# A change to a kernel

A Trainium2 kernel in raw Bass. Each change is traced through the code before it is run; then its result is given, and at the end why.

## The inputs

From the reference program:

~~~python
D_MODEL = 2048
BATCH = 1
SEQ = 256
DEPTH = 2
DEC_BATCH = 8
DEC_SEQ = 4
PAST_LEN = 2048
PAGE_SIZE = 128
N_MIXERS = 2
HEAD_SIZE = 64
N_HEADS = D_MODEL // HEAD_SIZE
DECAY_LORA = max(32, int(round(D_MODEL ** 0.5 * 1.8 / 32)) * 32)
AAA_LORA = max(32, int(round(D_MODEL ** 0.5 * 1.8 / 32)) * 32)
MV_LORA = max(32, int(round(D_MODEL ** 0.5 * 1.3 / 32)) * 32)
GATE_LORA = max(32, int(round(D_MODEL ** 0.8 * 0.6 / 32)) * 32)
GN_EPS = 64e-5
LN_EPS = 1e-5
POOL_WINDOWS = (2, 4, 8, 16)
POOL_GROUPS = len(POOL_WINDOWS)
POOL_GROUP_WIDTH = D_MODEL // POOL_GROUPS
POOL_BUF = max(POOL_WINDOWS) - 1
D_FF = int(math.ceil(8 * D_MODEL / 3 / 256)) * 256
ALPHA = (2 * DEPTH) ** 0.25
BETA = (8 * DEPTH) ** -0.25
N_RWKV = (DEPTH + N_MIXERS - 1) // N_MIXERS
N_POOL = DEPTH // N_MIXERS
kernel_name = "rwkv7_pool_interleaved_deepnorm_step"
_drawn_inputs = setup_inputs
def setup_inputs(seed: int = 0) -> dict:
    key = jax.random.key(seed)
    ks = iter(jax.random.split(key, 40))
    nrm = lambda shape, s: jax.random.normal(next(ks), shape, jnp.float32) * s
    D, H, N = D_MODEL, N_HEADS, HEAD_SIZE
    G, W = POOL_GROUPS, POOL_GROUP_WIDTH
    nv = max(N_RWKV - 1, 1)
    return {
        "x_prompt": nrm((BATCH, SEQ, D), 1.0),
        "x_sample": nrm((DEC_BATCH, DEC_SEQ, D), 1.0),
        "state_wkv": nrm((N_RWKV, DEC_BATCH, H, N, N), 0.3),
        "state_shift": nrm((N_RWKV, DEC_BATCH, D), 1.0),
        "state_pool": nrm((N_POOL, DEC_BATCH, POOL_BUF, D), 1.0),
        "ln_g": 1.0 + nrm((DEPTH, 2, D), 0.05),
        "ln_b": nrm((DEPTH, 2, D), 0.02),
        "rw_mu": jax.random.uniform(next(ks), (N_RWKV, 6, D), jnp.float32),
        "rw_wr": nrm((N_RWKV, D, D), D ** -0.5),
        "rw_wk": nrm((N_RWKV, D, D), D ** -0.5),
        "rw_wv": nrm((N_RWKV, D, D), D ** -0.5),
        "rw_wo": nrm((N_RWKV, D, D), D ** -0.5 * BETA),
        "rw_w0": jax.random.uniform(next(ks), (N_RWKV, D), jnp.float32, -3.0, 1.0),
        "rw_w1": nrm((N_RWKV, D, DECAY_LORA), D ** -0.5),
        "rw_w2": nrm((N_RWKV, DECAY_LORA, D), 0.1 * DECAY_LORA ** -0.5),
        "rw_a0": nrm((N_RWKV, D), 0.1),
        "rw_a1": nrm((N_RWKV, D, AAA_LORA), D ** -0.5),
        "rw_a2": nrm((N_RWKV, AAA_LORA, D), 0.3 * AAA_LORA ** -0.5),
        "rw_v0": nrm((nv, D), 0.1),
        "rw_v1": nrm((nv, D, MV_LORA), D ** -0.5),
        "rw_v2": nrm((nv, MV_LORA, D), 0.3 * MV_LORA ** -0.5),
        "rw_g1": nrm((N_RWKV, D, GATE_LORA), D ** -0.5),
        "rw_g2": nrm((N_RWKV, GATE_LORA, D), GATE_LORA ** -0.5),
        "rw_kk": 0.85 + nrm((N_RWKV, D), 0.05),
        "rw_ka": 1.0 + nrm((N_RWKV, D), 0.05),
        "rw_rk": nrm((N_RWKV, H, N), 0.1),
        "rw_gn_g": 1.0 + nrm((N_RWKV, D), 0.05),
        "rw_gn_b": nrm((N_RWKV, D), 0.02),
        "pool_w": nrm((N_POOL, G, W, W), W ** -0.5 * BETA),
        "pool_scale": 1.0 + nrm((N_POOL, D), 0.1),
        "ffn_w_in": nrm((DEPTH, D, 2 * D_FF), D ** -0.5),
        "ffn_w_down": nrm((DEPTH, D_FF, D), D_FF ** -0.5 * BETA),
    }
def setup_inputs(seed=0):
    import zlib
    import numpy as np
    out = dict(_drawn_inputs(seed))
    spreads = {}
    factors = {'rw_w1': 5.821, 'rw_w2': 5.273, 'rw_kk': 12.206, 'rw_gn_g': 5.953, 'rw_gn_b': 21.806}
    for name, (base, spread) in spreads.items():
        noise = np.random.default_rng([zlib.crc32(name.encode()), seed]).standard_normal(out[name].shape)
        drawn = base * np.exp(spread * noise) if base else spread * noise
        out[name] = jnp.asarray(drawn.astype(out[name].dtype))
    for name, factor in factors.items():
        out[name] = (out[name] * factor).astype(out[name].dtype)
    return out
~~~

## The kernel

This version passes the check below. Parts that the changes do not touch are left out, as marked.

~~~python
from contextlib import ExitStack
import numpy as np
import concourse.bass as bass
from concourse import mybir
F32 = mybir.dt.float32
F32R = mybir.dt.float32r
ACT = mybir.ActivationFunctionType
ALU = mybir.AluOpType
D = 2048
SEQ = 256
NSEQ, NSTEP = 8, 4
NS = NSEQ * NSTEP
T = SEQ + NS
HN = 64
H = D // HN
FF = 5632
P = 128
KC = D // P
# ... lines 19 to 28 left out
CH = 64
SLAB = dict(first=4, ffn0=24, pool=176, ffn1=180)
OUT = dict(first=0, o=20, ffn0=36, pool=156, ffn1=172)
FFN_SLABS, FFN_OUTS = 76, 60
# ... lines 33 to 41 left out
GATE, EARLY = 2, 3
UNITS = [("gate", u, 0) for u in range(6)] + [("early", m, a) for m in range(KC) for a in range(EARLY)]
UNITS += [("gate", u, 0) for u in (6, 7)] + [("late", m, 0) for m in range(KC)]
AHEAD, SLOTS = 3, 6
MU_ROW = dict(r=0, w=1, k=2, v=3, a=4, g=5)
PCOL = dict(w0=96, a0=112, k_k=128, k_a=144, r_k=160, gn_g=176, gn_b=192, scale=208, ln_g=256, ln_b=320)
def shape_constants():
# ... lines 49 to 62 left out
    half = lambda m: np.tile(m, (2, 1))
# ... lines 64 to 69 left out
    inv = np.ones((4, 16), np.float32)
    for g in range(4):
        w = 2 << g
        inv[g] = w / np.minimum(w, np.arange(16) + 1).astype(np.float32)
# ... lines 74 to 79 left out
    inv = np.concatenate([np.tile(inv.reshape(1, 64), (P, 1)), sel.reshape(P, 128)], 1)
    return perm, wkv, inv.astype(np.float32)
NW = P + 8 * CH + 64 + 8 + T + 1
class Chain:
    def __init__(self, eng, sem, per=0):
        self.eng, self.sem, self.per, self.i, self.n = eng, sem, per, 0, 0
    def turn(self, i):
# ... lines 87 to 92 left out
def build(nc, x_prompt, x_sample, state_wkv, state_shift, state_pool, ln_g, ln_b, rw_mu, rw_wr, rw_wk, rw_wv,
# ... lines 94 to 97 left out
    with ctx:
# ... lines 99 to 116 left out
        OMU = at("OMU", [P, 96], F32, after("PAR"))
        CP = at("CP", [P, 4 * P], F32, after("OMU"))
# ... lines 119 to 121 left out
        MH = [None, None]
        ML = [None, None]
        MH[0] = at("MH0", [P, KC, T], F32R, after("LHL"))
        ML[0] = at("ML0", [P, KC, T], F32R, after("MH0"))
        MH[1] = at("MH1", [P, KC, T], F32R, after("ML0"))
        ML[1] = at("ML1", [P, KC, T], F32R, after("MH1"))
        R = at("R", [P, KC, T], F32, after("ML1"))
        XX = at("XX", [P, KC, T], F32, after("R"))
        assert base + after("XX") <= nc.sbuf_usable_end, (base, after("XX"), nc.sbuf_usable_end)
        PR, PH, PL = [], [], []
# ... lines 132 to 156 left out
        TILES = dict(
            UT=[P, 2 * NS], K=[P, T], V=[P, T], SG=[P, T], A=[P, T], KK=[P, T], RKP=[P, T], BON=[P, T],
            S0N=[P, 4, P], S0T=[P, NSEQ, HN],
            AR=[P, 2, T], BK=[P, 2 * T],
            CS=[P, T], CSX=[P, T], PC=[P, T],
            TOK=[P, 2, 4, P], TS=[P, 3, HN],
# ... lines 163 to 169 stand in the diff
            pass
        pairs = []
        for b in range(2):
# ... lines 173 to 205 left out
        PS = [ctx.enter_context(nc.psum_tensor(f"PS{i}", [P, 512], F32)) for i in range(8)]
# ... lines 207 to 227 left out
        D0, D1 = PS[6], PS[7]
        def one(t, c):
            return t[:, bass.ds(c, 1), :].rearrange("p a t -> p (a t)")
        def chunk(z, i):
            return 2 * i + z.b
        def par(name, c):
            return PAR[:, bass.ds(PCOL[name] + c, 1)]
# ... lines 235 to 262 left out
        pc_used = sem("pc_used")
# ... lines 264 to 275 left out
        act_self = sem("act_self")
        hid_self = sem("hid_self")
        stores = sem("stores")
# ... lines 279 to 293 stand in the diff
                self.sem, self.steps, self.n, self.at = sem(f"{name}_pair{b}"), steps, len(steps), 0
            def done(self, ins, step):
                assert self.steps[self.at % self.n] == step, (step, self.steps[self.at % self.n])
                self.at += 1
                ins.then_inc(self.sem, 1)
# ... lines 299 to 301 left out
        for b, z in enumerate(pairs):
            z.pe, z.dve, z.act = Steps("pe", PE_STEPS, b), Steps("dve", DVE_STEPS, b), Steps("act", ACT_STEPS, b)
            z.npe, z.ndve, z.nact = (Steps("norm_" + n, steps, b) for n, steps in NORM_STEPS.items())
            z.dpe, z.ddve, z.dact = (Steps("dense_" + n, DENSE_STEPS[n], b) for n in ("pe", "dve", "act"))
            z.s0in, z.stored, z.store_done = sem(f"s0in{b}"), sem(f"stored{b}"), sem(f"store_done{b}")
        xkept = sem("xkept")
        xback = sem("xback")
# ... lines 309 to 326 stand in the diff
            for letter in order:
                if letter == "U":
# ... lines 329 to 364 left out
        ln = {n: sem("ln_" + n) for n in ("x", "mean", "cen", "sq", "var", "sd", "rstd", "scaled", "done", "lo", "sum", "pairs")}
        HALVED = {0: 0, 2: KC}
        st = {n: sem("st_" + n) for n in ("x", "c", "cm", "fix", "shift", "sq", "tree", "all", "mean", "off", "cen", "d2", "var",
# ... lines 368 to 381 left out
        def _(sp):
            sp.dma_start(CP[:, :], c_perm).then_inc(const_in, 16)
# ... lines 384 to 406 left out
            def fetch(p):
                for j in range(PIECES):
                    slot = j % 3
                    sp.wait_ge(pc_lo, p * PIECES + (j + 1))
                    cs = bass.ds(p * P, P)
# ... lines 412 to 429 left out
            for e, (kind, m, a) in enumerate(UNITS):
# ... lines 431 to 433 left out
                else:
                    k0 = a if kind == "early" else EARLY
# ... lines 436 to 463 left out
            for q in range(4):
                cs = slice(q * 512, (q + 1) * 512)
# ... lines 466 to 572 left out
        def _(pe):
            def three(out, wh, wl, xh, xl, first, last):
                pe.matmul(out, wh, xh, start=first, stop=False)
                pe.matmul(out, wh, xl, start=False, stop=False)
                return pe.matmul(out, wl, xh, start=False, stop=last)
# ... lines 578 to 623 left out
            hr = [slice(0, HN), slice(HN, P)]
            def flat(t):
                return t.rearrange("p a b -> p (a b)")
            def await_step(steps, step, i, turn=0):
                value = steps.value(step, i, turn)
                if not isinstance(i, int):
                    value = pe.to_reg(value)
                    pe.wait_ge(const_in, 16)
                pe.wait_ge(steps.sem, value)
            def pair(z, p, i, part, done):
                PA, PB, PC = z.B
                blocks = [(t, h, r) for t in range(2) for h in range(2) for r in range(2)]
                def norm(step):
                    if done is None:
                        return
# ... lines 639 to 644 stand in the diff
                        z.npe.done(pe.matmul(PC[:, 0:T], HEADAVG, z.YT, start=True, stop=True), "var")
                if part == DENSE:
                    def ready(steps, step, turn=0):
                        await_step(steps, step, i, turn)
                    def arrived(j):
                        pe.wait_ge(pc_lo, p * PIECES + (j + 4))
                    other = pairs[1 - z.b]
                    ago = z.b - 1
                    def columns(bank, j, k0, xh, xl):
                        arrived(j)
                        slot = j % 3
                        for k in range(4):
# ... lines 657 to 681 stand in the diff
                        yield
                    yield
                    return
                if part == NORM:
# ... lines 686 to 699 left out
                def per_head(bank, col, lhs, rhs):
                    for q in hr:
                        x = rhs(q)
                        n = x.shape[1] * (x.shape[2] if len(x.shape) > 2 else 1)
                        ins = pe.matmul(bank[q, col:col + n], lhs(q), x, start=True, stop=True)
                    return ins
                if part == FRONT:
# ... lines 707 to 712 stand in the diff
                    yield
                    norm("var")
                    yield
                    await_step(z.ndve, "cen", i, -1)
                    await_step(z.nact, "var", i, -1)
                    await_step(z.act, "s0t", i)
                    await_step(z.dact, "v", i)
                    await_step(z.dve, "feats", i)
                    feats = [z.AR[:, 0, :], z.BF[:, :], z.BK[:, z.KF_AT:2 * T], z.V]
# ... lines 722 to 731 left out
                    await_step(z.act, "tok", i)
# ... lines 733 to 742 left out
                for lv in LEVELS[part]:
                    await_step(z.dve, f"turn{lv - 1}" if lv else "turn", i)
# ... lines 745 to 750 left out
                    if lv == 2:
                        await_step(z.act, "qt", i)
                        for b in range(NSEQ):
                            for h in range(2):
                                ins = pe.matmul(PA[hr[h], 320 + b * 8:320 + (b + 1) * 8], z.S0T[hr[h], b, :], z.WR[hr[h], b, :],
# ... lines 756 to 761 stand in the diff
                    if lv == 4:
                        await_step(z.dve, "snw2", i)
                        for b in range(4):
                            ins = pe.transpose(PA[:, b * P:(b + 1) * P], z.UVX[:, 2 * b:2 * b + 2, :], IDN)
                    z.pe.done(ins, f"x{lv}")
                    yield
                    if lv == 0:
                        await_step(z.dve, "masks", i)
                    await_step(z.dve, f"x{lv}", i)
                    ins = blockwise(PB, 0, lambda q, u: z.XL[q, u, :], lambda q, u: z.TT[q, 1, u, :])
                    if lv == 0:
                        ins = per_head(PB, 256, lambda q: z.XL[q, 4, :], lambda q: z.TT[q, 1, 4, :])
                    if lv == 1:
# ... lines 775 to 781 stand in the diff
                    yield
                if part == FRONT:
                    return
                await_step(z.act, "mv", i)
# ... lines 786 to 795 left out
                col = lambda t, r: slice(t * P + r * CH, t * P + (r + 1) * CH)
                def state(c):
                    t, rr = c // 2, hr[c % 2]
# ... lines 799 to 805 left out
                for t in range(2):
                    for h in range(2):
                        pe.matmul(PA[hr[h], t * P:(t + 1) * P], z.TOK[:, t, 3, hr[h]], z.KR[:, t, h, :], start=t == 0,
                                  stop=False)
                yield
                for c in range(1, 4):
# ... lines 812 to 834 stand in the diff
            weave("D" * PHASES[DENSE], pair, (0, 0, DENSE))
            pe.wait_ge(wkv_const, 16)
            def units():
                bank = [D0, D1]
                n = 0
                def take_output(n):
                    if n < 2:
                        pe.wait_ge(pairs[1].dact.sem, pairs[1].dact.value("v", KC // 2 - 1))
                    else:
                        pe.wait_ge(*evicted(n - 2))
                for e, (kind, m, a) in enumerate(UNITS):
                    pe.wait_ge(pc_lo, 3 + ALL + e + 1)
                    slot = e % SLOTS
                    if kind == "gate":
                        for c in range(2):
                            take_output(n)
                            for k in range(2):
                                cs = slice((2 * k + c) * P, (2 * k + c + 1) * P)
# ... lines 853 to 857 left out
                        ins.then_inc(pc_used, 1)
# ... lines 859 to 861 left out
                    k0 = 4 * (EARLY if kind == "late" else a)
                    if first:
                        take_output(n)
                    pe.wait_ge(ygl_ready, k0 + 4)
# ... lines 866 to 868 left out
                    ins.then_inc(pc_used, 1)
# ... lines 870 to 876 left out
            def layer_norm(k):
                if k == 2:
                    mean_of(range(13, KC))
                else:
                    pe.wait_ge(ln["x"], KC)
                    pe.matmul(PS[4][:, 0:T], AVG, SUM[:, :], start=True, stop=True).then_inc(ln["mean"], 1)
                for q in range(3):
                    if q < 2:
                        pe.wait_ge(ln["sq"], 4 * (k // 2) + q + 1)
# ... lines 886 to 889 left out
                ins.then_inc(ln["var"], 1)
# ... lines 891 to 908 left out
            def ffn(layer, lnk):
                for g in range(2):
                    s0 = SLAB[f"ffn{layer}"] + g * FFN_SLABS
# ... lines 912 to 945 left out
                    def outputs(i, js):
                        for j in js:
# ... lines 948 to 951 left out
                            for k in range(HH2):
                                kk = (j % 2) * HH2 + k
# ... lines 954 to 1017 left out
        def _(act):
# ... lines 1019 to 1041 left out
            def low_rank(j, n, rows, f):
                act.wait_ge(slab_used, SLAB["first"] + 2 + n + 1)
                if j >= 2:
                    act.wait_ge(lhl_ready, j - 1)
                act.activation(R[0:rows, 14 + j % 2, :], PS[n % 4][0:rows, 0:T], f).then_inc(lh_ready, 1)
                act.wait_ge(lh_ready, j + 1)
                act.activation(LHH[0:rows, j, :], R[0:rows, 14 + j % 2, :], ACT.Copy).then_inc(lhh_ready, 1)
            def last_mix(c):
                if c % 4 == 0:
                    act.wait_ge(*place_given("v", c))
                act.activation(MIXV[:, c, :], X[:, c, 1:T + 1], ACT.Copy,
                               scale=OMU[:, MU_ROW["v"] * KC + c:MU_ROW["v"] * KC + c + 1]).then_inc(tm_ready, 1)
# ... lines 1054 to 1059 left out
            for n, name in enumerate(FIRST):
# ... lines 1061 to 1069 left out
                else:
# ... lines 1071 to 1079 left out
                    act.activation(R[:, c, :], PS[n % 4][:, 0:T], ACT.Copy).then_inc(out_free, 1)
            hr = [slice(0, HN), slice(HN, P)]
            def flat(t):
                return t.rearrange("p a b -> p (a b)")
            def unit_hi(e):
                if e < len(UNITS):
                    slot = e % SLOTS
                    act.wait_ge(*landed(e))
                    act.wait_ge(pc_used, free_after(e))
                    act.activation(PH[slot][:, :], PR[slot][:, :], ACT.Copy).then_inc(pc_hi, 1)
            def piece_hi(p, j):
# ... lines 1091 to 1094 left out
                slot, round = j % 3, j // 3
                per = 64 if slot == 1 else 48
                act.wait_ge(pc_landed[slot], p * per + ((16, 48, 64)[round] if slot == 1 else 16 * round + 16))
                act.wait_ge(pc_used, p * PIECES + (j + 1))
                rows, n = (DL, 2 * P) if j == 4 else (P, 512)
                act.activation(PH[slot][0:rows, 0:n], PR[slot][0:rows, 0:n], ACT.Copy).then_inc(pc_hi, 1)
            def pair(z, p, i, part, done):
                PA, PB, PC = z.B
                def await_step(steps, step, turn=0):
                    act.wait_ge(steps.sem, steps.value(step, i, turn))
                def norm(step):
                    if done is None:
                        return
                    if step == "sq":
                        act.wait_ge(z.ndve.sem, z.ndve.value("cen", done))
                        z.nact.done(act.activation(z.YT, one(R, chunk(z, done)), ACT.Square), "sq")
                    if step == "var":
                        act.wait_ge(z.npe.sem, z.npe.value("var", done))
                        z.nact.done(act.activation(z.YT, PC[:, 0:T], ACT.Copy, bias=GN_EPS), "var")
                    if step == "sd":
# ... lines 1115 to 1121 stand in the diff
                            await_step(z.dve, "feats", -1)
                            if not isinstance(i, int) or i:
                                act.wait_ge(z.ndve.sem, z.ndve.value("norm", i, -2))
# ... lines 1125 to 1140 stand in the diff
                        if ph in slots:
                            piece_hi(p, slots[ph])
                        yield
# ... lines 1144 to 1154 left out
                if part == FRONT:
                    await_step(z.dve, "csx")
# ... lines 1157 to 1162 left out
                    await_step(z.pe, "s0")
# ... lines 1164 to 1166 left out
                    await_step(z.pe, "tok")
# ... lines 1168 to 1175 left out
                for lv in LEVELS[part]:
                    if lv == 1:
                        await_step(z.pe, "x1")
                        act.activation(z.MVS[:, :], PA[:, 128:128 + HN], ACT.Copy)
                        act.activation(z.WR[:, :, 4:8], z.AR[:, 1, SEQ:T].rearrange("p (b t) -> p b t", b=NSEQ), ACT.Copy)
# ... lines 1181 to 1186 stand in the diff
                    yield
                    if lv == 1:
                        await_step(z.pe, "t1")
                        z.act.done(act.activation(z.QT[:, :], PA[:, 224:224 + NS], ACT.Copy), "qt")
# ... lines 1191 to 1197 left out
                for r in range(2):
                    act.activation(z.WT[:, :, r * CH:(r + 1) * CH],
                                   (PB, PC)[r][:, 0:128].rearrange("p (t s) -> p t s", t=2), ACT.Copy)
                act.activation(z.U[0:CH, 0, :], PA[0:CH, 0:P], ACT.Copy)
                z.act.done(act.activation(flat(z.Q[:, :, :]), PA[:, 0:256], ACT.Copy), "q")
# ... lines 1203 to 1211 stand in the diff
            piece_hi(0, 0)
            piece_hi(0, 1)
            begun = pair(pairs[0], 0, 0, DENSE, None)
# ... lines 1215 to 1224 left out
            def units():
                unit_hi(2)
                n = 0
                for e in range(len(UNITS) + 1):
                    unit_hi(e + AHEAD)
                    if e:
                        kind, m, a = UNITS[e - 1]
                        if kind == "gate":
                            for c in range(2 * m, 2 * m + 2):
                                act.wait_ge(yg_ready, c + 1)
                                act.activation(MH[0][:, c, :], R[:, c, :], ACT.Copy).then_inc(ygh_ready, 1)
                        if kind == "early" and a == EARLY - 1:
                            act.wait_ge(pc_used, 3 + ALL + e)
                            act.activation(OP[:, m, :], (D0, D1)[m % 2][:, 0:T], ACT.Copy).then_inc(early_ready, 1)
# ... lines 1239 to 1246 left out
            def third_hi(s0):
                act.wait_ge(raw_landed[2], 16 * (s0 // 4 + 1))
                if s0 == SLAB["ffn1"]:
                    act.wait_ge(pl["lo"], 4)
                act.activation(W3H[:, :], RAW[:, 2, :], ACT.Copy).then_inc(hi_ready, 1)
            def layer_norm(k):
                for q in range(4):
                    act.wait_ge(ln["cen"], 4 * (k // 2) + q + 1)
                    if q == 0:
                        act.activation(LNS[:, 1, 0:1], IDN[:, 0:1], ACT.Sqrt)
                    act.activation(SQ[:, 4 * q:4 * q + 4, :], X[:, 4 * q:4 * q + 4, 1:T + 1], ACT.Square)\
                       .then_inc(ln["sq"], 1)
                third_hi(SLAB["ffn0"] if k == 0 else SLAB["ffn1"])
                act.wait_ge(ln["var"], k // 2 + 1)
                act.activation(LNS[:, 0, :], PS[5][:, 0:T], ACT.Copy, bias=LN_EPS).then_inc(ln["sd"], 1)
                act.wait_ge(ln["sd"], 2 * (k // 2) + 1)
                act.activation(LNS[:, 0, :], LNS[:, 0, :], ACT.Sqrt).then_inc(ln["sd"], 1)
                with act.Fori(0, KC) as c:
# ... lines 1265 to 1268 left out
                    act.activation(xc, xc, ACT.Identity, bias=par("ln_b", k * KC + c)).then_inc(ln["done"], 1)
            def ffn(layer, n_after):
                for g in range(2):
                    s0 = SLAB[f"ffn{layer}"] + g * FFN_SLABS
# ... lines 1273 to 1387 left out
        def _(dve):
# ... lines 1389 to 1406 left out
            for c in range(KC):
# ... lines 1408 to 1413 left out
                if c % 4 == 3:
                    cs = slice(c - 3, c + 1)
# ... lines 1416 to 1435 left out
            def low_rank(j, rows):
                dve.wait_ge(lhh_ready, j + 1)
                dve.tensor_tensor(LHL[0:rows, j, :], R[0:rows, 14 + j % 2, :], LHH[0:rows, j, :].bitcast(F32),
                                  ALU.subtract).then_inc(lhl_ready, 1)
                dve.sem_inc(out_free, 1)
# ... lines 1441 to 1465 left out
            hr = [slice(0, HN), slice(HN, P)]
            def unit_lo(e):
                if e < len(UNITS):
                    slot = e % SLOTS
# ... lines 1470 to 1472 left out
            def piece_lo(p, j):
# ... lines 1474 to 1477 left out
                slot = j % 3
# ... lines 1479 to 1482 left out
            def pair(z, p, i, part, done):
                PA, PB, PC = z.B
                def await_step(steps, step, turn=0):
                    dve.wait_ge(steps.sem, steps.value(step, i, turn))
                def link(ins, step):
                    z.dve.done(ins, step)
                    await_step(z.dve, step)
                def norm(step):
                    if done is None:
                        return
                    c = chunk(z, done)
                    y = one(R, c)
                    def linked(ins, step):
                        z.ndve.done(ins, step)
                        dve.wait_ge(z.ndve.sem, z.ndve.value(step, done))
                    if step == "cen":
                        dve.wait_ge(z.npe.sem, z.npe.value("mean", done))
                        dve.wait_ge(z.dve.sem, z.dve.value("yout", done))
                        z.ndve.done(dve.tensor_tensor(y, y, PB[:, 0:T], ALU.subtract), "cen")
# ... lines 1502 to 1519 stand in the diff
                    return
                if part == NORM:
                    norm("cen")
# ... lines 1523 to 1534 left out
                if part == FRONT:
                    await_step(z.dact, "sg")
                    link(dve.tensor_tensor_scan(z.CS[:, :], NOTSTART, z.SG, 0.0, ALU.mult, ALU.add), "cs")
                    z.dve.done(dve.tensor_tensor(z.CSX[:, :], z.CS[:, :], z.SG, ALU.subtract), "csx")
                    norm("cen")
                    await_step(z.dact, "a")
                    link(dve.tensor_scalar(z.RKP, z.A, -1.0, par("k_a", p), ALU.add, ALU.mult), "kt")
                    link(dve.scalar_tensor_tensor(out=z.K, in0=z.RKP, scalar=1.0, in1=z.K, op0=ALU.add,
# ... lines 1543 to 1552 stand in the diff
                    dve.tensor_tensor(z.BF[:, :], z.BF[:, :], z.CS[:, :], ALU.mult)
# ... lines 1554 to 1559 stand in the diff
                        return (PA, PB)[h][:, 256 * f:256 * (f + 1)].rearrange("p (t n s) -> p t n s", t=2, n=2)[:, :, n, :]
                    def strict(to, f, h):
                        return dve.tensor_tensor(to[:, h:4:2, :], products(f, h, 0), bcast(M_CHUNK, 2), ALU.mult)
                    def diagonal(to, f, h):
                        four = [P, 2, 2, CH]
                        return dve.tensor_tensor(to[:, :, h, :].rearrange("p t (j s) -> p t j s", j=2),
                                                 products(f, h, 1).unsqueeze(2).broadcast_to(four),
                                                 M_INCL.rearrange("p (j s) -> p j s", j=2).unsqueeze(1).broadcast_to(four),
                                                 ALU.mult)
# ... lines 1569 to 1588 stand in the diff
                for lv in LEVELS[part]:
                    await_step(z.pe, f"x{lv}")
                    n = 4 if lv else 5
# ... lines 1592 to 1606 stand in the diff
                    if lv < 4:
                        await_step(z.dve, f"t{lv}")
                        z.dve.done(turned(4), f"turn{lv}")
                    if lv == 2:
                        await_step(z.dve, "utc")
# ... lines 1612 to 1624 left out
                await_step(z.pe, "s0c")
                z.dve.done(dve.tensor_scalar(z.ST[:, 1, :], PC[:, 384:384 + HN], z.PC[:, CH - 1:CH], None, ALU.mult),
                           "st0")
                yield
                for c in range(1, 4):
# ... lines 1630 to 1650 stand in the diff
                mu = PAR[:, MU_ROW["v"] * KC + c:MU_ROW["v"] * KC + c + 1]
                to = MIXV[:, c, :]
                dve.wait_ge(tm_ready, 4 + c + 1)
                dve.scalar_tensor_tensor(out=to[:, 0:SEQ], in0=X[:, c, 0:SEQ], scalar=mu, in1=to[:, 0:SEQ],
                                         op0=ALU.mult, op1=ALU.add)
                dve.scalar_tensor_tensor(out=to[:, SEQ:T], in0=XPS[:, c, :], scalar=mu, in1=to[:, SEQ:T],
                                         op0=ALU.mult, op1=ALU.add).then_inc(mt_ready, 1)
# ... lines 1658 to 1673 left out
            def units():
# ... lines 1675 to 1679 left out
                for e in range(len(UNITS) + 2):
# ... lines 1681 to 1685 left out
                    if 0 < e <= len(UNITS):
                        kind, m, a = UNITS[e - 1]
                        if kind == "gate":
                            for c in range(2 * m, 2 * m + 2):
                                z = pairs[c % 2]
                                dve.wait_ge(z.ndve.sem, z.ndve.value("done", c // 2))
                                if c % 2:
                                    dve.wait_ge(pc_used, 3 + ALL + e)
# ... lines 1694 to 1697 left out
                        if kind == "late":
                            dve.wait_ge(pc_used, 3 + ALL + e)
# ... lines 1700 to 1703 left out
                    if 0 <= b < 4:
                        cs = slice(4 * b, 4 * b + 4)
# ... lines 1706 to 1708 left out
                        dve.scalar_tensor_tensor(out=X[:, cs, 1:T + 1], in0=X[:, cs, 1:T + 1], scalar=ALPHA,
                                                 in1=OP[:, cs, :], op0=ALU.mult, op1=ALU.add).then_inc(added, 1)
# ... lines 1711 to 1715 left out
                dve.wait_ge(z.ndve.sem, z.ndve.value("done", KC // 2 - 1))
# ... lines 1717 to 1771 left out
                    dve.tensor_tensor(four(q), four(q), every(CMS[:, 0, :]), ALU.subtract).then_inc(st["cen"], 1)
# ... lines 1773 to 1795 left out
            def ffn(layer, n_after):
                for g in range(2):
                    s0 = SLAB[f"ffn{layer}"] + g * FFN_SLABS
# ... lines 1799 to 1873 left out
            link = Chain(dve, pl["self"])
# ... lines 1875 to 1914 left out
                    dve.scalar_tensor_tensor(out=X[:, n, 1:T + 1], in0=PS[m][:, 0:T], scalar=par("scale", n),
                                             in1=X[:, n, 1:T + 1], op0=ALU.mult, op1=ALU.add).then_inc(out_free, 1)
# ... lines 1917 to 1969 left out
~~~

## The check

Each version is built for the chip and then run in the instruction-level simulator with its race detector on. The run must end, and the outputs must be finite and agree with the reference within bounds. A version can fail by a data race, a semaphore race, a deadlock, NaN or inf, wrong values, a read of memory that it has not written, or a refusal by the build. The simulator fills memory that was never written with NaN and refuses most reads of bytes that still belong to an earlier tile. The race detector takes semaphore waits and drains, with what follows from them, as order. Queue order serves between TensorE's matmuls and transposes, except in the row-tile case below; on another engine it does not order a compute instruction's write after an earlier compute instruction's read, whatever the distance. It also counts as data races, when nothing orders them, two engines on one PSUM bank and 32-partition quadrant, reads included; two matmuls from different row tiles of one tiling mode into one bank and quadrant; and two Pool instructions in which different Q7 cores both read or both write the same 16 partitions, the cores being counted from each operand's start partition. A wait on an engine's compute instruction covers its earlier compute instructions. Most reads of SBUF or PSUM bytes last written under another tensor's name are refused, padding included.

## Change 1, to the kernel above

~~~diff
--- before.py
+++ after.py
@@ -163,7 +163,7 @@
             RB=[P, 2, 2, P], KA=[P, 4, CH], KR=[P, 2, 2, P], LT=[P, 5, CH],
             TT=[P, 2, 5, CH], XL=[P, 5, CH],
             WR=[P, NSEQ, 8], QT=[P, NS], MVS=[P, HN], YS=[P, NS],
-            ST=[P, 2, HN], SPD=[P, HN], SOP=[P, HN])
+            ST=[P, 4, HN], SPD=[P, HN], SOP=[P, HN])
         SHARED = dict(MV=("BK", 4 * T, [P, 4, HN]), WT=("CS", 0, [P, 2, P]), Q=("CSX", 0, [P, 4, HN]),
                       U=("BK", 0, [P, 2, P]), UVX=("S0N", 0, [P, NSEQ, HN]), SOS=("S0N", 0, [P, 4, P]))
         class Tiles:
@@ -279,15 +279,15 @@
         final_stores = sem("final_stores")
         levels = [f"{n}{lv}" for lv in range(5) for n in ("x", "t")]
         later = [f"{n}{c}" for c in range(1, 4) for n in ("u", "s")]
-        PE_STEPS = (["s0", "tok", "prod"] + levels + ["q", "s0c"] + later + ["y"])
-        DVE_STEPS = (["cs", "csx", "kt", "kt2", "bfa", "rkp", "feats", "sm", "tit", "ti", "turn", "masks"]
+        PE_STEPS = (["s0", "tok", "prod"] + levels + ["q", "s0c"] + later + ["y", "fin"])
+        DVE_STEPS = (["cs", "csx", "kt", "kt2", "bfa", "feats", "rkp", "sm", "tit", "ti", "turn", "masks"]
                      + ["x0", "t0", "turn0", "x1", "t1", "turn1", "x2", "t2", "utc", "turn2", "uvx"]
                      + ["x3", "t3", "snw", "turn3", "snw2", "x4", "t4", "bonv", "st0"]
-                     + [f"{n}{c}" for c in range(1, 4) for n in ("spd", "u", "st")]
-                     + ["yr", "yout"])
-        ACT_STEPS = ["decays", "s0t", "tok", "wr", "qt", "sos", "mv", "q", "sop"]
-        DENSE_STEPS = dict(pe=["w", "kn"], act=["k", "kk", "sq", "sg", "a", "root", "v"], dve=["inv", "unit"])
-        NORM_STEPS = dict(pe=["mean", "var"], dve=["cen", "rstd", "norm", "scale", "done"], act=["sq", "var", "sd"])
+                     + [f"{n}{c}" for c in range(1, 4) for n in ("u", "st")]
+                     + ["yout"])
+        ACT_STEPS = ["decays", "s0t", "tok", "wr", "qt", "ys", "sos", "mv", "q", "spd1", "spd2", "spd3", "yr", "sop"]
+        DENSE_STEPS = dict(pe=["w", "kn"], act=["k", "kk", "sq", "sg", "a", "root", "v"], dve=["inv0", "inv1", "unit"])
+        NORM_STEPS = dict(pe=["mean", "var"], dve=["cen", "rstd", "norm", "done"], act=["sq", "var", "sd"])
         class Steps:
             def __init__(self, name, steps, b):
                 assert len(set(steps)) == len(steps)
@@ -309,18 +309,18 @@
         XKEEP = nc.dram_tensor("x_keep", [P, KC, T], F32, kind="Internal").ap()
         FRONT, BACK, NORM, DENSE = 0, 1, 2, 3
         LEVELS = [range(3), range(3, 5)]
-        PHASES = [11, 13, 5, 11]
-        ORDER = {"pe": "FDBDFBFDBFDBFDDFBDBFBDBFBFBDBFBDBDF", "dve": "FBFDFDBDBDFBDFFBDBFBBDFBDBDFBDFDBBF",
-                 "act": "FBFBDDFDDFDBBFDBDFBFBDBDFBFBFDDFBBB"}
+        PHASES = [11, 13, 5, 12]
+        ORDER = {"pe": "FDBDFBFDBFBDFFBDFBDFBDFBDFBDFBDBBDBD", "dve": "FBFDFDBDBDFBFFFBDFBDFBDFBDDFBDFBBBDBD",
+                 "act": "FBDFBDFDBFBDDFFBFBFDBFBDDFBDFBDBBBDD"}
         TAIL = {"pe": ("UFUBBUUFUBFUUFBUBFUBUUFUUFBUFUBUBUUFUBUUBUUBUFBUFU",
                        "BNUNBBBNBBNBBUNBUBUBBB",
                        "UNUUUUNUUNNN"),
-                "dve": ("UUFBUUUBFUBUFUUBFBFUFUBUUFUBFUBUUUUFBBUUBUUBFUUUFB",
-                       "NBBBBUNUBNBNBBNBBBBBU",
-                       "UUUUUNUUNNNUUUUUUN"),
-                "act": ("UUFUUBUBFUUFUUBBBUBFUFBUUBUBFUUFUFUUBUBUFUUFUFUUBUB",
-                       "NBUBUBNBBBNBNUBBUUBNBBUB",
-                       "NUUUNUUUUNUNN")}
+                "dve": ("UUFBUUUBFUBUFUUBFFBFUFUBUUFUBFUBUUUUFBBUUBUUBFUUUFB",
+                        "NBBBBUNUBNBNBBNBBBBBU",
+                        "UUUUUNUUNNNUUUUUUN"),
+                "act": ("UUFUUBUBFUUFUUBBBUBFUFUBUUBUBFUUFUFUUBUBUUFUUFUFUUBUB",
+                        "NBUBUBNBBBNBNUBBUUBNBBUB",
+                        "NUUUNUUUUNUNN")}
         def weave(order, program, *parts, units=None):
             running = {"FBND"[part]: program(pairs[b], 2 * i + b, i, part, normed[0] if normed else None)
                        for b, i, part, *normed in parts}
@@ -639,6 +639,7 @@
                     y = one(R, chunk(z, done))
                     if step == "mean":
                         await_step(z.dve, "yout", done)
+                        await_step(z.act, "yr", done)
                         z.npe.done(pe.matmul(PB[:, 0:T], HEADAVG, y, start=True, stop=True), "mean")
                     if step == "var":
                         await_step(z.nact, "sq", done)
@@ -657,25 +658,37 @@
                             ins = three(bank[:, 0:T], PH[slot][:, k * P:(k + 1) * P], PL[slot][:, k * P:(k + 1) * P],
                                         xh[:, k0 + k, :], xl[:, k0 + k, :], k0 + k == 0, k0 + k == KC - 1)
                         ins.then_inc(pc_used, 1)
+                    def half(bank, j, k0, part, xh, xl):
+                        if part == 0:
+                            arrived(j)
+                        slot = j % 3
+                        for k in (2 * part, 2 * part + 1):
+                            ins = three(bank[:, 0:T], PH[slot][:, k * P:(k + 1) * P], PL[slot][:, k * P:(k + 1) * P],
+                                        xh[:, k0 + k, :], xl[:, k0 + k, :], k0 + k == 0, k0 + k == KC - 1)
+                        if part == 1:
+                            ins.then_inc(pc_used, 1)
                     def low_rank(bank, n):
                         return three(bank[:, 0:T], PH[1][0:DL, n * P:(n + 1) * P], PL[1][0:DL, n * P:(n + 1) * P],
                                      LHH[0:DL, n, :], LHL[0:DL, n, :], True, True)
                     ready(other.dact, "root", ago)
                     for j in range(4):
                         columns(D0, j, 4 * j, MH[1], ML[1])
+                        if j == 3:
+                            ready(other.dact, "v", ago)
+                            arrived(4)
+                            z.dpe.done(low_rank(D1, 0), "w")
                         yield
-                    ready(other.dact, "v", ago)
-                    arrived(4)
-                    z.dpe.done(low_rank(D1, 0), "w")
-                    yield
                     ready(z.dact, "sq")
                     low_rank(D0, 1).then_inc(pc_used, 1)
-                    yield
                     ready(z.dact, "sg")
                     if isinstance(p, int) and p == 0:
                         pe.wait_ge(mixlo_ready, MIXED)
-                    for j in range(5, 9):
-                        columns(D1, j, 4 * (j - 5), MH[0], ML[0])
+                    columns(D1, 5, 0, MH[0], ML[0])
+                    yield
+                    for j in range(6, 9):
+                        half(D1, j, 4 * (j - 5), 0, MH[0], ML[0])
+                        yield
+                        half(D1, j, 4 * (j - 5), 1, MH[0], ML[0])
                         if j == 6:
                             ready(z.dact, "a")
                             z.dpe.done(pe.matmul(D0[:, 0:T], HEADS, z.YT, start=True, stop=True), "kn")
@@ -707,6 +720,7 @@
                     norm("mean")
                     pe.wait_ge(z.s0in, 64 * i + 64)
                     await_step(z.dve, "yout", i, -1)
+                    await_step(z.act, "yr", i, -1)
                     for b in range(4):
                         ins = pe.transpose(PA[:, b * P:(b + 1) * P], z.S0N[:, b, :], IDN)
                     z.pe.done(ins, "s0")
@@ -756,6 +770,7 @@
                                                 start=True, stop=True)
                     if lv == 3:
                         await_step(z.dve, "uvx", i)
+                        await_step(z.act, "ys", i)
                         for h in range(2):
                             ins = pe.matmul(PA[hr[h], :], z.TS[hr[h], 1, :], z.UVX[hr[h], :, :],
                                             start=True, stop=True)
@@ -775,7 +790,7 @@
                         await_step(z.act, "wr", i)
                         ins = per_head(PA, 224, lambda q: z.MVS[q, :], lambda q: z.TT[q, 1, 4, 0:NS])
                     if lv == 2:
-                        ins = per_head(PA, 256, lambda q: z.UT[q, :], lambda q: CP[q, q])
+                        ins = per_head(PB, 256, lambda q: z.UT[q, :], lambda q: CP[q, q])
                     if lv == 4:
                         ins = blockwise(PC, 256, lambda q, u: z.KA[q, u, :], lambda q, u: z.TOK[q, u // 2, 3, hr[u % 2]])
                     z.pe.done(ins, f"t{lv}")
@@ -812,23 +827,26 @@
                     t, rr = c // 2, hr[c % 2]
                     await_step(z.dve, f"st{c - 1}", i)
                     for h in range(2):
-                        ins = pe.matmul((PB, PC)[h][rr, 448:512], z.WT[hr[h], t, rr], z.ST[hr[h], c % 2, :],
+                        ins = pe.matmul((PB, PC)[h][rr, 448:512], z.WT[hr[h], t, rr], z.ST[hr[h], c, :],
                                         start=True, stop=True)
                     z.pe.done(ins, f"u{c}")
-                    for h in range(2):
-                        pe.matmul(PA[hr[h], col(t, c % 2)], z.ST[hr[h], c % 2, :],
-                                  z.AR[hr[h], 1, c * CH:(c + 1) * CH], start=False, stop=False)
+                    if c == 3:
+                        for d in range(1, 4):
+                            for h in range(2):
+                                pe.matmul(PA[hr[h], col(d // 2, d % 2)], z.ST[hr[h], d, :],
+                                          z.AR[hr[h], 1, d * CH:(d + 1) * CH], start=False, stop=False)
                     yield
                     await_step(z.dve, f"u{c}", i)
                     z.pe.done(state(c), f"s{c}")
                     if c == 3:
                         for t in range(2):
                             for h in range(2):
-                                pe.matmul(PA[hr[h], t * P:(t + 1) * P], z.U[:, t, hr[h]], z.RB[:, t, h, :],
-                                          start=False, stop=t == 1)
+                                ins = pe.matmul(PA[hr[h], t * P:(t + 1) * P], z.U[:, t, hr[h]], z.RB[:, t, h, :],
+                                                start=False, stop=t == 1)
+                        z.pe.done(ins, "y")
                     yield
                 await_step(z.dve, "st3", i)
-                z.pe.done(per_head(PC, 128, lambda q: z.ST[q, 0, :], lambda q: CP[q, q]), "y")
+                z.pe.done(per_head(PC, 128, lambda q: z.ST[q, 0, :], lambda q: CP[q, q]), "fin")
                 yield
             pe.wait_ge(lhl_ready, 4)
             pe.wait_ge(out_free, 4 + len(FIRST))
@@ -1115,7 +1133,7 @@
                         act.wait_ge(z.nact.sem, z.nact.value("var", done))
                         z.nact.done(act.activation(z.YT, z.YT, ACT.Sqrt), "sd")
                 if part == DENSE:
-                    slots = {0: 2, 1: 3, 2: 4, 3: 5, 4: 6, 6: 7, 7: 8, 8: 9, 9: 10}
+                    slots = {0: 2, 1: 3, 2: 4, 3: 5, 4: 6, 5: 7, 7: 8, 9: 9, 11: 10}
                     for ph in range(PHASES[DENSE]):
                         if ph == 4:
                             act.wait_ge(pc_used, p * PIECES + 7)
@@ -1125,16 +1143,15 @@
                             z.dact.done(act.activation(z.K, D0[:, 0:T], ACT.Copy), "k")
                             z.dact.done(act.activation(z.KK, D0[:, 0:T], ACT.Copy, scale=par("k_k", p)), "kk")
                             z.dact.done(act.activation(z.YT, D0[:, 0:T], ACT.Square, scale=par("k_k", p)), "sq")
-                        if ph == 5:
                             await_step(z.dpe, "w")
                             z.dact.done(act.activation(z.SG, D1[:, 0:T], ACT.Sigmoid, bias=par("w0", p)), "sg")
-                        if ph == 6:
+                        if ph == 5:
                             act.wait_ge(pc_used, p * PIECES + 8)
                             z.dact.done(act.activation(z.A, D0[:, 0:T], ACT.Sigmoid, bias=par("a0", p)), "a")
-                        if ph == 8:
+                        if ph == 7:
                             await_step(z.dpe, "kn")
                             z.dact.done(act.activation(z.YT, D0[:, 0:T], ACT.Sqrt), "root")
-                        if ph == 10:
+                        if ph == 11:
                             act.wait_ge(pc_used, p * PIECES + 12)
                             await_step(z.dve, "bonv", -1)
                             z.dact.done(act.activation(z.V, D1[:, 0:T], ACT.Copy), "v")
@@ -1181,6 +1198,11 @@
                         z.act.done(act.activation(z.WR[:, :, 0:4],
                                                   PA[:, 192:192 + NS].rearrange("p (b t) -> p b t", b=NSEQ),
                                                   ACT.Copy), "wr")
+                    if lv == 2:
+                        await_step(z.dve, "x2")
+                        z.act.done(act.activation(z.YS[:, :].rearrange("p (b t) -> p b t", b=NSEQ),
+                                                  PA[:, 320:384].rearrange("p (b n) -> p b n", b=NSEQ)[:, :, 4:8],
+                                                  ACT.Copy), "ys")
                     if lv == 4:
                         await_step(z.pe, "x4")
                         z.act.done(act.activation(flat(z.SOS[:, :, :]), PA[:, :], ACT.Copy), "sos")
@@ -1203,9 +1225,14 @@
                 yield
                 yield
                 for c in range(1, 4):
-                    yield
-                    yield
-                await_step(z.pe, "y")
+                    await_step(z.dve, f"st{c - 1}")
+                    z.act.done(act.activation(z.SPD[:, :], z.ST[:, c, :], ACT.Copy,
+                                              scale=z.PC[:, (c + 1) * CH - 1:(c + 1) * CH]), f"spd{c}")
+                    yield
+                    yield
+                await_step(z.dve, "yout")
+                z.act.done(act.activation(one(R, p)[:, 0:SEQ], PA[:, 0:SEQ], ACT.Copy), "yr")
+                await_step(z.pe, "fin")
                 act.wait_ge(z.store_done, i + 1)
                 z.act.done(act.activation(z.SOP[:, :], PC[:, 128:128 + HN], ACT.Copy), "sop")
                 yield
@@ -1502,18 +1529,21 @@
                     if step == "rest":
                         dve.wait_ge(z.nact.sem, z.nact.value("sd", done))
                         linked(dve.reciprocal(z.YT, z.YT), "rstd")
-                        linked(dve.tensor_tensor(y, y, z.YT, ALU.mult), "norm")
-                        linked(dve.tensor_scalar(y, y, par("gn_g", c), par("gn_b", c), ALU.mult, ALU.add), "scale")
-                        z.ndve.done(dve.tensor_tensor(y, y, z.BON, ALU.add), "done")
+                        linked(dve.scalar_tensor_tensor(out=y, in0=y, scalar=par("gn_g", c), in1=z.YT, op0=ALU.mult,
+                                                        op1=ALU.mult), "norm")
+                        z.ndve.done(dve.scalar_tensor_tensor(out=y, in0=y, scalar=par("gn_b", c), in1=z.BON, op0=ALU.add,
+                                                             op1=ALU.add), "done")
                 if part == DENSE:
-                    slots = {0: 2, 1: 3, 2: 4, 3: 5, 4: 6, 6: 7, 7: 8, 8: 9, 9: 10}
+                    slots = {0: 2, 1: 3, 2: 4, 3: 5, 4: 6, 5: 7, 7: 8, 10: 9, 11: 10}
                     for ph in range(PHASES[DENSE]):
                         if ph in slots:
                             piece_lo(p, slots[ph])
+                        if ph == 8:
+                            await_step(z.dact, "root")
+                            z.ddve.done(dve.reciprocal(z.YT[:, 0:T // 2], z.YT[:, 0:T // 2]), "inv0")
                         if ph == 9:
-                            await_step(z.dact, "root")
-                            z.ddve.done(dve.reciprocal(z.YT, z.YT), "inv")
-                            await_step(z.ddve, "inv")
+                            z.ddve.done(dve.reciprocal(z.YT[:, T // 2:T], z.YT[:, T // 2:T]), "inv1")
+                            await_step(z.ddve, "inv1")
                             z.ddve.done(dve.scalar_tensor_tensor(out=z.KK, in0=z.YT, scalar=1e12, in1=z.KK, op0=ALU.min,
                                                                  op1=ALU.mult), "unit")
                         yield
@@ -1543,10 +1573,9 @@
                                                   op1=ALU.mult), "kt2")
                     await_step(z.ddve, "unit")
                     z.dve.done(dve.tensor_tensor(z.BF[:, :], z.KK, z.A, ALU.mult), "bfa")
-                    link(dve.scalar_tensor_tensor(out=z.RKP, in0=one(R, p), scalar=par("r_k", p), in1=z.K,
-                                                  op0=ALU.mult, op1=ALU.mult), "rkp")
                     yield
                     await_step(z.act, "decays")
+                    await_step(z.dve, "bfa")
                     dve.scalar_tensor_tensor(out=z.AR[:, 0, :], in0=z.KK, scalar=-1.0, in1=z.CSX[:, :], op0=ALU.mult,
                                              op1=ALU.mult)
                     dve.tensor_tensor(z.AR[:, 1, :], one(R, p), z.PC[:, :], ALU.mult)
@@ -1554,6 +1583,8 @@
                     dve.tensor_tensor(z.BK[:, T:T + NS], z.K[:, SEQ:T], z.CS[:, SEQ:T], ALU.mult)
                     z.dve.done(dve.tensor_tensor(z.BK[:, z.KF_AT:2 * T], z.K[:, 0:SEQ], z.CS[:, 0:SEQ], ALU.mult), "feats")
                     yield
+                    z.dve.done(dve.scalar_tensor_tensor(out=z.RKP, in0=one(R, p), scalar=par("r_k", p), in1=z.K,
+                                                        op0=ALU.mult, op1=ALU.mult), "rkp")
                     yield
                     await_step(z.pe, "prod")
                     def products(f, h, n):
@@ -1569,20 +1600,19 @@
                     strict(z.LT, 0, 0)
                     strict(z.LT, 0, 1)
                     z.dve.done(dve.tensor_tensor(z.LT[:, 4, :], PC[:, 0:64], MS_PROD, ALU.mult), "sm")
-                    strict(z.KA, 1, 0)
                     await_step(z.dve, "sm")
                     z.dve.done(dve.tensor_tensor(z.TT[:, 1, :, :], z.LT[:, :, :], bcast(M_ONE, 5), ALU.mult), "tit")
-                    strict(z.KA, 1, 1)
+                    strict(z.KA, 1, 0)
                     await_step(z.dve, "tit")
                     z.dve.done(dve.tensor_tensor(z.TT[:, 1, :, :], z.TT[:, 1, :, :], bcast(IDC, 5), ALU.add), "ti")
-                    diagonal(z.RB, 0, 0)
+                    strict(z.KA, 1, 1)
                     await_step(z.dve, "ti")
                     z.dve.done(turned(5), "turn")
+                    yield
+                    diagonal(z.RB, 0, 0)
                     diagonal(z.RB, 0, 1)
                     diagonal(z.KR, 1, 0)
                     z.dve.done(diagonal(z.KR, 1, 1), "masks")
-                    yield
-                    norm("rest")
                     yield
                 was = PA[:, 320:384].rearrange("p (b n) -> p b n", b=NSEQ)
                 seqs = lambda t: t.rearrange("p (b t) -> p b t", b=NSEQ)
@@ -1592,15 +1622,17 @@
                     if lv == 2:
                         await_step(z.act, "qt")
                         dve.tensor_tensor(seqs(z.UT[:, 0:NS]), was[:, :, 0:4], seqs(z.QT[:, :]), ALU.add)
-                        dve.tensor_copy(seqs(z.YS[:, :]), was[:, :, 4:8])
                     z.dve.done(dve.tensor_tensor(z.XL[:, 0:n, :], PC[:, 0:n * CH].rearrange("p (u t) -> p u t", u=n),
                                                  bcast(M_LEVEL[lv], n), ALU.mult), f"x{lv}")
                     yield
+                    if lv == 0:
+                        norm("rest")
+                        yield
                     await_step(z.pe, f"t{lv}")
                     transposed = z.TT[:, 1, 0:n, :].rearrange("p u t -> p (u t)")
                     z.dve.done(dve.tensor_tensor(transposed, PB[:, 0:n * CH], transposed, ALU.add), f"t{lv}")
                     if lv == 2:
-                        z.dve.done(dve.tensor_tensor(z.TS[:, 2, :], PA[:, 256:256 + HN], z.TS[:, 2, :], ALU.add), "utc")
+                        z.dve.done(dve.tensor_tensor(z.TS[:, 2, :], PB[:, 256:256 + HN], z.TS[:, 2, :], ALU.add), "utc")
                     if lv == 3:
                         z.dve.done(dve.tensor_tensor(z.UVX[:, :, :], PA[:, :].rearrange("p (b v) -> p b v", b=NSEQ),
                                                      z.S0T[:, :, :], ALU.add), "snw")
@@ -1630,21 +1662,19 @@
                     t, r = c // 2, c % 2
                     rr = hr[r]
                     end = z.PC[:, (c + 1) * CH - 1:(c + 1) * CH]
-                    await_step(z.dve, f"st{c - 1}")
-                    z.dve.done(dve.tensor_scalar(z.SPD[:, :], z.ST[:, r, :], end, None, ALU.mult), f"spd{c}")
                     await_step(z.pe, f"u{c}")
                     for h in range(2):
                         ins = dve.tensor_tensor(z.U[rr, t, hr[h]], (PB, PC)[h][rr, 448:512], z.Q[rr, 2 * t + h, :], ALU.add)
                     z.dve.done(ins, f"u{c}")
                     yield
                     await_step(z.pe, f"s{c}")
-                    await_step(z.dve, f"spd{c}")
-                    z.dve.done(dve.scalar_tensor_tensor(out=z.ST[:, (c + 1) % 2, :], in0=PC[:, 384:384 + HN],
+                    await_step(z.act, f"spd{c}")
+                    z.dve.done(dve.scalar_tensor_tensor(out=z.ST[:, (c + 1) % 4, :], in0=PC[:, 384:384 + HN],
                                                         scalar=end, in1=z.SPD[:, :], op0=ALU.mult, op1=ALU.add),
                                f"st{c}")
                     yield
                 await_step(z.pe, "y")
-                z.dve.done(dve.tensor_scalar(one(R, p)[:, 0:SEQ], PA[:, 0:256], 1.0, None, ALU.mult), "yr")
+                await_step(z.act, "ys")
                 z.dve.done(dve.tensor_tensor(one(R, p)[:, SEQ:T], PA[:, 256:256 + NS], z.YS[:, :], ALU.add), "yout")
                 yield
             def last_mix(c):
~~~

### Trace

1. The hunks in order.
   - `ST` grows from 2 to 4 blocks.
   - Step lists: PE gains `fin`. DVE loses `spd*` and `yr` and reorders `feats, rkp`. ACT gains `ys`, `spd1..3`, `yr`. Dense has `inv0, inv1`, and norm loses `scale`.
   - Order strings change, and `PHASES[DENSE]` is 12.
   - PE: waits on `yr` and `ys`. Dense is split by `half`. The t2 transpose moves from PA to PB columns 256:320. The `ST` products wait until c == 3, and `y` moves ahead of `fin`.
   - ACT: dense phases shift; `ys`, `spd`, `yr` are added.
   - DVE: two-op norm, split reciprocal, later `rkp` and `rest`, `ST` slot mod 4, shorter `yout`.

2. Space. `ST` adds 2·64·4 = 512 bytes per pair, 1 KiB for both. The left-out lines hold the placement, so no total can be formed; growth is small.

3. Do the strings match the generators? PE dense: 4 yields for j = 0..3, 1 after `columns(D1, 5, ...)`, 2·3 in the half loop, 1 at the end = 12. DVE FRONT: bfa, feats, rkp, turn, masks = 5, then x0, rest, t0 and two yields for each of two levels = 12. `ORDER` holds F/B/D of 11/13/12 on PE, 12/13/12 on DVE and 11/13/12 on ACT. The first DVE tail string holds 12 F and 13 B. The first ACT tail string holds 11 F but 14 B, against 13 B in the old string and 13 in `ORDER`; it also has two more U's. Whether `weave` tolerates a spent generator is in left-out lines. `PHASES[FRONT]` remains 11 with 12 DVE yields. This stays a small open risk.

4. Are `done` calls in list order? PE: `s3`, `y`, `fin`. DVE: `bfa`, `feats`, `rkp`, `sm`. ACT: `qt` at lv 1, `ys` at lv 2, `sos`, `mv`, `q`, `spd1..3`, `yr`, `sop`. Each agrees with its list.

5. Can the next dense overwrite `z.K` while `rkp` still reads it? ACT waits for `feats` at -1, and `rkp` now follows `feats`. However, ACT's FRONT of that turn contains `await_step(z.dve, "x2")` ahead of the new `ys`, and it precedes that pair's next dense. x2 is DVE F11, after `rkp` in F3, and a wait covers earlier instructions. This reader is protected.

6. `RKP` itself: `kt2` reads it and `rkp` rewrites it on DVE. `await_step(z.dve, "bfa")` lies between and covers `kt2`; the same wait orders `bfa` before the multiply into `BF`. The PE reader of `RKP` is in left-out lines. Its 288 columns would not survive the x0 write of PC 0:320 beside full PA and PB products, which places it late, after waits on x3 or x4.

7. `ST` by hand. st0 writes block 1. For c = 1, u1 reads block 1 and st1 writes block 2; c = 2 reads 2 and writes 3; c = 3 reads 3 and writes (3+1)%4 = 0. At c = 3 PE multiplies blocks 1, 2, 3 after st2, before anything rewrites them. `fin` reads block 0 after `st3`. Next turn's st0 follows `yout`, which awaited PE `y`. No block is overwritten early.

8. `SPD`: ACT awaits st{c-1}, whose instruction read the previous `SPD`, then writes. DVE awaits `spd{c}`. For c = 1, st0 follows the previous st3. The activation takes a [P,1] scale in SBUF, which the Trainium skill's ScalarE page allows as a per-partition pointer. Both hazards close.

9. Bank PA at level 2. ACT reads 320:384 for `ys` after DVE's x2, so DVE's own PA reads are over. Would the old t2 product collide? It now goes to PB 256:320, whose blockwise output uses 0:256, and DVE reads `utc` from PB. x3 awaits `ys` before writing PA. The Trainium skill's PSUM page counts reads of two engines on one bank and quadrant as a collision; these waits exclude it.

10. Bank PA at the end. `y` follows every PA product; `u3` covers all of `U`. DVE awaits `y` and `ys`, reads PA 256:288, then increments `yout`. ACT awaits `yout` before reading PA 0:256. PE awaits both `yout` and `yr` before `s0` and before `mean` into PB. `cen` awaits `mean`, so both halves of R are complete. `fin` writes PC after st3 read it; `sop` awaits `fin`. The reads of one bank are serialized.

11. Norm: `rstd` is linked, then `y = y*g*rstd` is linked, then `y = (y+b)+BON`. The value is unchanged algebraically. `YT` is last read by `norm`, the step ACT awaits at -2 before its dense squares. The move behind x0 stays within the same FRONT.

12. Dense. `inv0` handles columns 0:144 after `root`, `inv1` 144:288; awaiting `inv1` covers both. D1 `w` waits for the other pair's `v`; piece 5 enters D1 after `sg`. D0 takes `a` after `sq`, and `kn` after `a`. Piece 7 is converted at ACT and DVE phase 5 and used at PE phase 7; piece 8 at phase 7 and used at phase 9. Piece 9 needs piece 6 used (PE phase 6) at ACT phase 9; piece 10 is converted at phase 11. The last piece's increment releases `v` at phase 11. The counters agree.

13. Can the new waits close a cycle? ACT stops at F10 (letter 26) for DVE F11 (letter 28). Before letter 28 DVE needs `root` from ACT D8 (letter 25) and `spd1` from ACT B7 (letter 21): both earlier. PE x2 (letter 26) needs `qt`, ACT F9 (letter 22). ACT B13 (letter 34) waits for DVE B13 (letter 36), preceded by DVE D11, which needs piece 9 from ACT D10 (letter 31). PE B12 needs only u3. At ACT D5 (letter 13), `w` comes from PE D4 (letter 12), whose piece 4 is from letter 8 on ACT and DVE. No cycle appears in the steady loop.

14. Correction to step 3's weight: DVE's FRONT count was updated in both strings, while the surplus ACT letters only ask for one more `next`. They point to a tolerant weaver rather than a lost phase, though the printed lines do not prove it.

15. Forecast: the riskiest new access is ACT's PA read for `yr`, closed by `await_step(z.dve, "yout")` and PE's `await_step(z.act, "yr", i, -1)`. No certain fault was found; the surplus tail letter and the unseen placement remain. A pass is expected.

Verdict before the run: it passes the check (chance of passing: 84 in 100).

### Result

The version deadlocked.

~~~text
DeadlockException: Deadlock detected!
simulate(): machine quiescent with 10 timeline(s) still parked — deadlock:
  Core 0: PE waits for ACT, ACT waits for PE.
  The program has branches, so an instruction said to be still to come may never run.
  Core 0: PE is stuck at I-8674 (Matmult, kernel.py:643): act_pair0 (Sem158) is 124 and must be >= 125. ACT I-15981 (Activation, kernel.py:1234) would add 1, but comes 3 instructions after I-15976, where ACT is stuck; 1 more instruction would add to it.
  Core 0: ACT is stuck at I-15976 (Activation, kernel.py:1265): pc_used (Sem139) is 173 and must be >= 174. PE I-8688 (Matmult, kernel.py:577) would add 1, but comes 13 instructions after I-8674, where PE is stuck; 45 more instructions would add to it.
  Core 0: PL is stuck at I-1117 (DMACopy, kernel.py:525): act_pair0 (Sem158) is 124 and must be >= 126. ACT I-15981 (Activation, kernel.py:1234) would add 1, but comes 3 instructions after I-15976, where ACT is stuck; 1 more instruction would add to it.
  Core 0: SP is stuck at I-393 (DMACopy, kernel.py:437): pc_lo (Sem138) is 176 and must be >= 177. DVE I-19668 (TensorTensor, kernel.py:1498) would add 1, but comes 9 instructions after I-19652, where DVE is stuck; 42 more instructions would add to it.
  Core 0: DVE is stuck at I-19652 (EventSemaphore, just before kernel.py:1528): norm_pe_pair0 (Sem159) is 16 and must be >= 17. PE I-8674 (Matmult, kernel.py:643) would add 1, but PE is stuck at it; 1 more instruction would add to it
~~~

## Trying a fix

The numbers place the stop after the steady loop. PE waits in `norm("mean")` for act_pair0 125, the last `yr` of pair 0. ACT stands at the early-unit copy: with ALL = 144, 174 = 3 + 144 + 27, so it needs the 27th unit. PE has passed 26, the count of U in its first tail string; its next string, "BNUNBBB...", puts N before the 27th. ACT's string puts that copy before the B holding `yr`. The added `await_step(z.act, "yr", done)` closes this cycle. A repair must order units consistently with `yr`. PE needs unit 27 before N. For pair 1, ACT's "NBUBUB..." reaches the copy after unit 33 before its last B, while PE's third string has N before unit 33; those copies must follow `yr`.

~~~diff
--- before.py
+++ after.py
@@ -314,5 +314,5 @@
                  "act": "FBDFBDFDBFBDDFFBFBFDBFBDDFBDFBDBBBDD"}
         TAIL = {"pe": ("UFUBBUUFUBFUUFBUBFUBUUFUUFBUFUBUBUUFUBUUBUUBUFBUFU",
-                       "BNUNBBBNBBNBBUNBUBUBBB",
+                       "BUNNBBBNBBNBBUNBUBUBBB",
                        "UNUUUUNUUNNN"),
                 "dve": ("UUFBUUUBFUBUFUUBFFBFUFUBUUFUBFUBUUUUFBBUUBUUBFUUUFB",
@@ -320,6 +320,6 @@
                         "UUUUUNUUNNNUUUUUUN"),
                 "act": ("UUFUUBUBFUUFUUBBBUBFUFUBUUBUBFUUFUFUUBUBUUFUUFUFUUBUB",
-                        "NBUBUBNBBBNBNUBBUUBNBBUB",
-                        "NUUUNUUUUNUNN")}
+                        "NBUBBNBBBNBNBBBNBBBUUUUU",
+                        "NUUUNUUUNNNUU")}
         def weave(order, program, *parts, units=None):
             running = {"FBND"[part]: program(pairs[b], 2 * i + b, i, part, normed[0] if normed else None)
~~~

Unit 27 has its low pieces already, since pc_lo is 176 and 174 is needed, so PE can run it before the mean and release ACT to `yr`. In the second tail ACT keeps one early unit, enough for the conversions DVE needs, and finishes pair 1 before the later copies. All letter counts are kept. The third string places the norm phases before the 42nd unit. The risk is another order cycle through left-out unit or norm phases. Chance of passing: 77 in 100.

The patched version passed the check.

The run confirms that each `yr` is reached without the wait cycle; the patched version was not run on a chip. The patch cures the fault by reordering letters, and no wait was dropped. It gives up the interleaving of five ACT unit letters with pair 1's BACK phases. The two other reorderings, PE's and the third ACT string's, were not tested alone, so the latter's need is unproven. ALL = 144 was inferred, since its definition is left out.

## Why change 1 failed

The rule that decides the case: semaphore waits on in-order queues must not form a cycle, and moving a producing step to another engine adds that engine's whole queue in front of it to the wait. Before the change `norm("mean")` awaited only DVE's `yout`, so ACT's last B could come late without holding up `mean`. The Trainium skill's page on debugging hangs lists unsatisfiable semaphore waits as a cause, so a chip would hang too; not run.

The trace in hindsight. Step 13 went wrong by scope: "No cycle appears in the steady loop" was the whole test of the new waits for a cycle, and no step walked `TAIL`. Step 15 named the right wait family but, of PE's two `yr` waits, quoted only the FRONT wait as closing the read. It never asked where ACT reaches `yr` relative to its U letters.

The printed strings give the warning. ACT has 29 U's before pair 0's `yr`, and PE's second string puts N ahead of its U. For pair 1, ACT has 35 U's before `yr`, so it first reaches e = 33, an early copy that needs 33 units from PE, while PE's third string has only one U before its first N. That second cycle is likely but was never run by itself; the patched version removes it.

Step 3 miscounted. Both the old and new first ACT strings hold 13 B's; only two U's were added. The "14 B" and step 14's "surplus ACT letters" are therefore false. They turned attention to `weave` tolerating a spent generator, away from letter order.

To carry over. When a step moves to another engine in a hand-woven schedule, walk the tail strings as well as the loop: count the unit letters each engine passes before producing and before awaiting the moved step. A producer that must first wait for a unit which the consumer issues after its own wait closes a cycle.
